# A change to a kernel

A Trainium2 kernel in Tile. Each change is traced through the code before it is run; then its result is given, and at the end why.

## The inputs

From the reference program:

~~~python
D_MODEL = 1024
BATCH = 1
SEQ = 128
DEPTH = 2
DEC_BATCH = 1
DEC_SEQ = 512
PAST_LEN = 128
GRID_W = 64
CONV_W = 512
N_HEADS = 8
HEAD_DIM = 64
ATTN_W = N_HEADS * HEAD_DIM
POOL_W = 512
POOL_SIZES = (2, 4, 8, 16)
POOL_GROUP = POOL_W // len(POOL_SIZES)
N_BRANCH = 3
BRANCH_W = 512
WIN_H_MAX = 8
WIN_W = 16
Q_BLK_W = 16
K_BAND_W = Q_BLK_W + WIN_W
CTX_Q_BLOCK = 128
D_FF = 2816
CONV_K = 3
EPS = 1e-6
IN_W = 3 * CONV_W + 3 * ATTN_W + POOL_W + N_BRANCH * D_MODEL
kernel_name = "hybrid_diffusion_prefix_trunk_step"
F32 = jnp.float32
_drawn_inputs = setup_inputs
def setup_inputs(seed: int = 0) -> dict:
    key = jax.random.key(seed)
    ks = jax.random.split(key, 24)
    nrm = jax.random.normal
    D = D_MODEL
    return {
        "x_prompt": nrm(ks[0], (BATCH, SEQ, D), F32),
        "x_sample": nrm(ks[1], (DEC_BATCH, DEC_SEQ, D), F32),
        "cache_kv": nrm(ks[2], (DEC_BATCH, DEPTH, 2, N_HEADS, PAST_LEN, HEAD_DIM), F32),
        "c": nrm(ks[3], (DEC_BATCH, D), F32),
        "c_ctx": nrm(ks[4], (D,), F32),
        "w_mod": nrm(ks[5], (DEPTH, D, 6 * D), F32) * (0.5 * D ** -0.5),
        "b_mod": nrm(ks[6], (DEPTH, 6 * D), F32) * 0.02,
        "g_norm1": 1.0 + 0.02 * nrm(ks[7], (DEPTH, D), F32),
        "g_norm2": 1.0 + 0.02 * nrm(ks[8], (DEPTH, D), F32),
        "w_in": nrm(ks[9], (DEPTH, D, IN_W), F32) * D ** -0.5,
        "conv_w": nrm(ks[10], (DEPTH, CONV_K, CONV_W), F32) * CONV_K ** -0.5,
        "rpb": nrm(ks[11], (DEPTH, N_HEADS, 2 * WIN_H_MAX - 1, 2 * WIN_W - 1), F32) * 0.1,
        "pool_w": nrm(ks[12], (DEPTH, len(POOL_SIZES), POOL_GROUP, POOL_GROUP), F32) * POOL_GROUP ** -0.5,
        "pool_scale": 1.0 + 0.02 * nrm(ks[13], (DEPTH, POOL_W), F32),
        "w_branch": nrm(ks[14], (DEPTH, N_BRANCH, BRANCH_W, D), F32) * BRANCH_W ** -0.5,
        "w_out": nrm(ks[15], (DEPTH, D, D), F32) * D ** -0.5,
        "ffn_w_up": nrm(ks[16], (DEPTH, D, 2 * D_FF), F32) * D ** -0.5,
        "ffn_conv": nrm(ks[17], (DEPTH, CONV_K, D_FF), F32) * CONV_K ** -0.5,
        "ffn_w_down": nrm(ks[18], (DEPTH, D_FF, D), F32) * D_FF ** -0.5,
        "g_final": 1.0 + 0.02 * nrm(ks[19], (D,), F32),
    }
def setup_inputs(seed=0):
    import zlib
    import numpy as np
    out = dict(_drawn_inputs(seed))
    spreads = {}
    factors = {'cache_kv': 3.418,
     'g_norm1': 2.813,
     'g_norm2': 6.731,
     'rpb': 23.856,
     'pool_scale': 8.0,
     'g_final': 8.174}
    for name, (base, spread) in spreads.items():
        noise = np.random.default_rng([zlib.crc32(name.encode()), seed]).standard_normal(out[name].shape)
        drawn = base * np.exp(spread * noise) if base else spread * noise
        out[name] = __import__('jax').numpy.asarray(drawn.astype(out[name].dtype))
    for name, factor in factors.items():
        out[name] = (out[name] * factor).astype(out[name].dtype)
    return out
~~~

## The kernel

This version passes the check below.

~~~python
from contextlib import ExitStack
import numpy as np
import concourse.bacc as bacc
import concourse.bass as bass
import concourse.tile as tile
from concourse import mybir
from concourse._compat import with_exitstack
from concourse.bass_utils import run_bass_kernel_spmd
F32 = mybir.dt.float32
F32R = mybir.dt.float32r
AF = mybir.ActivationFunctionType
ALU = mybir.AluOpType
P = 128
D = 1024
KD = D // P
L = 2
NLAT = 512
NCTX = 128
N = NLAT + NCTX
HALF = 320
HL = 256
HC = 64
DFF = 2816
KF = DFF // P
EPS = 1e-6
BIG = 1e30
BAND = (0, 8, 24, 32)
VAR = (0, 1, 1, 2)
NTMP = 8
NRAW = 3
NW = 2
NLEAD = 2
FTAGS = [("qk", 10)] * 10 + [("vm", 9)] * 9 + [("yc", 8)] * 3
VECN = {"b_mod": 48, "g1": 8, "g2": 8, "conv_w": 12, "ffn_conv": 66, "pool_scale": 4, "g_final": 8}
VEC = {}
NVEC = 0
for _name, _n in VECN.items():
    VEC[_name] = NVEC
    NVEC += _n * (1 if _name == "g_final" else 2)
PARTS = ((0, 11), (11, 22))
KSPLIT = (6, 5)
PADW = 644
LAT0, CTX0 = 1, 515
PPW = 672
PLAT0, PCTX0 = 8, 536
def halves(ap, n):
    return ap.rearrange("p (c n) -> p c n", c=2)
@with_exitstack
def hybrid_kernel(ctx: ExitStack, tc: tile.TileContext, a):
    nc = tc.nc
    const = ctx.enter_context(tc.tile_pool(name="const", bufs=1))
    wp = ctx.enter_context(tc.tile_pool(name="wp", bufs=1))
    act = ctx.enter_context(tc.tile_pool(name="act", bufs=1))
    sm = ctx.enter_context(tc.tile_pool(name="sm", bufs=3))
    psm = ctx.enter_context(tc.tile_pool(name="psm", bufs=3, space=bass.MemoryType.PSUM))
    pss = ctx.enter_context(tc.tile_pool(name="pss", bufs=2, space=bass.MemoryType.PSUM))
    dram = ctx.enter_context(tc.tile_pool(name="dram", bufs=1, space=bass.MemoryType.DRAM))
    ident = const.tile([P, P], F32, name="ident")
    nc.scalar.dma_start(ident, a["ident"])
    mask = const.tile([P, 3, 256], F32, name="mask")
    nc.scalar.dma_start(mask, a["mask"])
    ones = const.tile([P, 1], F32, name="ones")
    nc.vector.memset(ones, 1.0)
    bms = []
    for i in range(2):
        t = const.tile([P, 3, 384], F32, name=f"bm{i}")
        nc.gpsimd.memset(t[:, :, 256:384], 0.0)
        bms.append(t)
    vecs = const.tile([P, NVEC], F32, name="vecs")
    for name, n in VECN.items():
        for l in range(1 if name == "g_final" else L):
            o = VEC[name] + l * n
            nc.scalar.dma_start(vecs[:, o:o + n], a[name] if name == "g_final" else a[name][l])
    def vec(name, l, i, n=1):
        o = VEC[name] + l * VECN[name] + i
        return vecs[:, o:o + n]
    mod = [const.tile([P, 48, 2], F32, name=f"mod{l}") for l in range(L)]
    scale1 = [const.tile([P, 2, 8, 2], F32, name=f"scale1_{l}") for l in range(L)]
    xs = dram.tile([P, KD, N], F32, name="xs")
    count = [0]
    def uid(s):
        count[0] += 1
        return f"{s}_{count[0]}"
    def big(tag, bufs, dt=F32):
        return act.tile([P, N], dt, tag=tag, bufs=bufs, name=uid(tag))
    def tmp(dt=F32, width=N):
        t = act.tile([P, PPW], dt, tag="tmp", bufs=NTMP, name=uid("tmp"))
        return t[:, :width]
    def mmps():
        return psm.tile([P, 2, 512], F32, tag="mm", name=uid("mm"))
    def smps():
        return pss.tile([P, 512], F32, tag="ps", name=uid("ps"))
    def block(src, n=1024):
        raw = wp.tile([P, 1024], F32, tag="raw", bufs=NRAW, name=uid("raw"))
        nc.sync.dma_start(raw[:, :n], src)
        hi = wp.tile([P, 1024], F32R, tag="hi", bufs=NW, name=uid("hi"))
        lo = wp.tile([P, 1024], F32R, tag="lo", bufs=NW, name=uid("lo"))
        nc.scalar.copy(hi[:, :n], raw[:, :n])
        nc.vector.tensor_tensor(lo[:, :n], raw[:, :n], hi[:, :n].bitcast(F32), ALU.subtract)
        return hi, lo
    def cols(blk, k, w=P):
        return blk[0][:, k * w:(k + 1) * w], blk[1][:, k * w:(k + 1) * w]
    def gemm(ps, wts, xt, chunks=(0, 1)):
        n = len(wts)
        for k in range(n):
            (wh, wl), (xh, xl) = wts[k], xt[k]
            for c in chunks:
                nc.tensor.matmul(ps[:, c, :HALF], lhsT=wh, rhs=xh[:, c * HALF:(c + 1) * HALF],
                                 start=(k == 0), stop=False)
            for c in chunks:
                nc.tensor.matmul(ps[:, c, :HALF], lhsT=wh, rhs=xl[:, c * HALF:(c + 1) * HALF],
                                 start=False, stop=False)
            for c in chunks:
                nc.tensor.matmul(ps[:, c, :HALF], lhsT=wl, rhs=xh[:, c * HALF:(c + 1) * HALF],
                                 start=False, stop=(k == n - 1))
    def split(src, hi, lo):
        nc.scalar.copy(hi, src)
        nc.vector.tensor_tensor(lo, src, hi.bitcast(F32), ALU.subtract)
    def load_cond():
        out = []
        for name in ("c", "c_ctx"):
            ts = []
            for i in range(2):
                t = big("yc", 8)
                nc.sync.dma_start(t[:, :512], a[name][:, i * 512:(i + 1) * 512].to_broadcast([P, 512]))
                nc.scalar.activation(t[:, :512], t[:, :512], AF.Silu)
                ts.append(t)
            out.append(ts)
        return out
    def mod_block(l, i, cond):
        raw = wp.tile([P, 1024], F32, tag="raw", bufs=NRAW, name=uid("raw"))
        nc.sync.dma_start(raw, a["w_mod"][l, i])
        acc = sm.tile([P, 2, 2], F32, tag="macc", name=uid("macc"))
        scr = tmp(width=512)
        for s in range(2):
            for hf in range(2):
                nc.vector.scalar_tensor_tensor(
                    scr, raw[:, hf * 512:(hf + 1) * 512], 1.0, cond[s][hf][:, :512],
                    ALU.mult, ALU.mult, accum_out=acc[:, s, hf:hf + 1])
        nc.vector.scalar_tensor_tensor(
            mod[l][:, i, :], acc[:, :, 0], vec("b_mod", l, i), acc[:, :, 1], ALU.add, ALU.add)
    def mod_scale(l, which, k):
        i = (1, 4)[which] * 8 + k
        nc.vector.tensor_scalar(scale1[l][:, which, k, :], mod[l][:, i, :], 1.0,
                                vec(("g1", "g2")[which], l, k), ALU.add, ALU.mult)
    def rstd(x, c):
        sl = slice(c * HALF, (c + 1) * HALF)
        acc = None
        for k in range(KD):
            sq = act.tile([P, 384], F32, tag="s", bufs=4, name=uid("sq"))[:, :HALF]
            nc.scalar.activation(sq, x[k][:, sl], AF.Square)
            if acc is None:
                acc = sq
            else:
                nc.vector.tensor_tensor(acc, acc, sq, ALU.add)
        st = smps()
        blks = (0, 128, 192)
        for b, o in enumerate(blks):
            nc.tensor.matmul(st[:, b:b + 1], lhsT=acc[:, o:o + P], rhs=ones, start=True, stop=True)
        v = sm.tile([P, 3], F32, tag="rv", name=uid("rv"))
        r = sm.tile([P, 3], F32, tag="rr", name=uid("rr"))
        t = sm.tile([P, 3], F32, tag="rt", name=uid("rt"))
        nc.vector.tensor_scalar(v, st[:, :3], 1.0 / D, EPS, ALU.mult, ALU.add)
        nc.scalar.activation(t, v, AF.Sqrt)
        nc.vector.reciprocal(r, t)
        nc.vector.tensor_tensor(t, v, r, ALU.mult)
        nc.vector.tensor_tensor(t, t, r, ALU.mult)
        nc.vector.tensor_scalar(t, t, -0.5, 1.5, ALU.mult, ALU.add)
        nc.vector.tensor_tensor(r, r, t, ALU.mult)
        rb = smps()
        for b, (o, w) in enumerate(((0, 128), (128, 128), (256, 64))):
            nc.tensor.matmul(rb[:, o:o + w], lhsT=r[:, b:b + 1].to_broadcast([P, P]),
                             rhs=ident[:, P - w:], start=True, stop=True)
        return rb
    def norm_half(x, c, l, which, h, before=None):
        rb = rstd(x, c)
        for k in range(KD):
            if before is not None:
                before(k)
            t = act.tile([P, 384], F32, tag="s", bufs=4, name=uid("xr"))[:, :HALF]
            nc.vector.tensor_tensor(t, rb[:, :HALF], x[k][:, c * HALF:(c + 1) * HALF], ALU.mult)
            sh = mod[l][:, (0, 3)[which] * 8 + k, :]
            sc = scale1[l][:, which, k, :]
            for s, (o, w) in enumerate(((0, HL), (HL, HC))):
                if s == 1 or k % 2:
                    nc.vector.tensor_scalar(t[:, o:o + w], t[:, o:o + w], sc[:, s:s + 1], sh[:, s:s + 1],
                                            ALU.mult, ALU.add)
                else:
                    nc.scalar.activation(t[:, o:o + w], t[:, o:o + w], AF.Identity,
                                         bias=sh[:, s:s + 1], scale=sc[:, s:s + 1])
            hh, hl = h[k]
            split(t, hh[:, c * HALF:(c + 1) * HALF], hl[:, c * HALF:(c + 1) * HALF])
    def pair_tiles(n, tag, bufs):
        return [(big(tag, bufs, F32R), big(tag, bufs, F32R)) for _ in range(n)]
    def lat(t):
        return t.rearrange("p (c n) -> p c n", c=2)[:, :, 0:HL]
    def ctxv(t):
        return t.rearrange("p (c n) -> p c n", c=2)[:, :, HL:HALF]
    def h2(t, w):
        return t.rearrange("p (c n) -> p c n", c=2)
    def proj_in(l, i, h):
        blk = block(a["w_in"][l, i])
        ps = mmps()
        gemm(ps, [cols(blk, k) for k in range(KD)], h)
        return ps
    def leading(n, src, h, order=(0, 1)):
        blks = [block(src(i)) for i in range(n)]
        pss_ = [mmps() for _ in range(n)]
        for c in order:
            for b, p in zip(blks, pss_):
                gemm(p, [cols(b, k) for k in range(KD)], h, chunks=(c,))
        return pss_
    def padded():
        t = tmp(width=PADW)
        nc.gpsimd.memset(t[:, 0:1], 0.0)
        nc.gpsimd.memset(t[:, 513:515], 0.0)
        nc.gpsimd.memset(t[:, 643:644], 0.0)
        return t
    def pad_views(t):
        return (h2(t[:, LAT0:LAT0 + NLAT], HL), h2(t[:, CTX0:CTX0 + NCTX], HC))
    def dwconv(t, name, l, i, n):
        acc = tmp(width=PADW)
        w = [vec(name, l, j * n + i) for j in range(3)]
        inner = slice(1, PADW - 1)
        nc.scalar.activation(acc[:, inner], t[:, inner], AF.Copy, scale=w[1])
        nc.vector.scalar_tensor_tensor(acc[:, inner], t[:, 0:PADW - 2], w[0], acc[:, inner], ALU.mult, ALU.add)
        nc.vector.scalar_tensor_tensor(acc[:, inner], t[:, 2:PADW], w[2], acc[:, inner], ALU.mult, ALU.add)
        return acc
    def load_x(src):
        out = []
        for k in range(KD):
            t = big("mx", 8)
            nc.sync.dma_start(t, src[:, k, :])
            out.append(t)
        return out
    def qkv(l, h, more):
        qs, ks = [], []
        def evac_q(ps):
            q = big("qk", 10)
            blocked = q[:, 0:NLAT].rearrange("p (j r i) -> p r j i", j=4, i=16)
            for c in range(2):
                nc.scalar.activation(blocked[:, 4 * c:4 * c + 4],
                                     ps[:, c, 0:HL].rearrange("p (r j i) -> p r j i", j=4, i=16), AF.Copy, scale=-0.125)
            nc.scalar.activation(h2(q[:, NLAT:], HC), ps[:, :, HL:HALF], AF.Copy, scale=-0.125)
            qs.append(q)
        def evac_k(ps):
            t = len(ks)
            kt = big("qk", 10)
            nc.scalar.copy(h2(kt[:, :NLAT], HL), ps[:, :, 0:HL])
            nc.scalar.copy(h2(kt[:, NLAT:], HC), ps[:, :, HL:HALF])
            nc.sync.dma_start(a["o_k"][l, t * P:(t + 1) * P, :], kt[:, NLAT:])
            ks.append(kt)
        for p in leading(NLEAD, lambda i: a["w_in"][l, 12 + i], h):
            evac_q(p)
            more()
        for t in range(NLEAD, 4):
            evac_q(proj_in(l, 12 + t, h))
            more()
        for t in range(4):
            evac_k(proj_in(l, 16 + t, h))
            more()
        vps = [mmps() for _ in range(3)]
        for b in range(4):
            blk = block(a["w_v"][l, b])
            for i in range(5):
                o = vps[i // 2][:, i % 2, :]
                tok = slice(i * P, (i + 1) * P)
                for kk in range(2):
                    k = 2 * b + kk
                    wh, wl = cols(blk, kk, 512)
                    xh, xl = h[k]
                    nc.tensor.matmul(o, lhsT=xh[:, tok], rhs=wh, start=(k == 0), stop=False)
                    nc.tensor.matmul(o, lhsT=xh[:, tok], rhs=wl, start=False, stop=False)
                    nc.tensor.matmul(o, lhsT=xl[:, tok], rhs=wh, start=False, stop=(k == KD - 1))
        vn = []
        for i in range(5):
            t = big("mx", 8)
            (nc.scalar.copy if i % 2 else nc.vector.tensor_copy)(t[:, :512], vps[i // 2][:, i % 2, :])
            vn.append(t)
        vb = [[big("vm", 9) for _ in range(2)] for _ in range(4)]
        vc = big("vm", 9)
        nc.sync.dma_start(vc[0:64, :512], vn[2][0:64, :512])
        nc.sync.dma_start(vc[64:128, :512], vn[4][64:128, :512])
        place = ((0, 0), (0, 64), (1, 0), (1, 64), (2, 64), (3, 0), (3, 64), (4, 0))
        for j in range(4):
            for r in range(8):
                ti, po = place[r]
                po += BAND[j]
                nc.sync.dma_start(vb[j][r // 4][(r % 4) * 32:(r % 4) * 32 + 32, :512], vn[ti][po:po + 32, :512])
        nc.sync.dma_start(a["o_v"][l], vc[:, :512])
        return qs, ks, vb, vc
    def softmax(s_ps, w, bias):
        s = act.tile([P, 384], F32, tag="s", bufs=4, name=uid("s"))
        m = sm.tile([P, 1], F32, tag="m", name=uid("m"))
        z = sm.tile([P, 1], F32, tag="z", name=uid("z"))
        if bias is not None:
            nc.vector.tensor_tensor_reduce(s[:, :w], s_ps[:, :w], bias, 1.0, 3e38, ALU.add, ALU.min, accum_out=m)
            src = s[:, :w]
        else:
            nc.vector.tensor_reduce(m, s_ps[:, :w], axis=mybir.AxisListType.X, op=ALU.min)
            src = s_ps[:, :w]
        nc.scalar.activation(s[:, :w], src, AF.Exp, bias=m, scale=-1.0, accum_out=z)
        nc.vector.reciprocal(z, z)
        nc.vector.tensor_scalar(s[:, :w], s[:, :w], z, None, ALU.mult)
        return s
    def attention(l, qs, ks, vb, vc):
        kc = act.tile([P, 4, P], F32, tag="kc", bufs=1, name=uid("kc"))
        nc.sync.dma_start(kc, a["kc"][l])
        vca = act.tile([P, 512], F32, tag="vca", bufs=1, name=uid("vca"))
        nc.sync.dma_start(vca, a["vc"][l])
        ya = []
        for t in range(4):
            yt = tmp()
            for e in range(2):
                bm = bms[e]
                nc.sync.dma_start(bm[:, :, 0:256], a["bias"][l, 2 * t + e])
                nc.gpsimd.tensor_tensor(bm[:, :, 0:256], mask, bm[:, :, 0:256], ALU.subtract)
            for j in range(4):
                pt = act.tile([P, 3, 2, P], F32, tag="pt", bufs=2, name=uid("pt"))
                for e in range(2):
                    hs = slice(e * 64, e * 64 + 64)
                    sp = smps()
                    q = qs[t][hs, j * P:(j + 1) * P]
                    kb = ks[t][hs, 0:NLAT].rearrange("p (r w) -> p r w", w=64)[:, :, BAND[j]:BAND[j] + 32]
                    nc.tensor.matmul(sp[:, 0:256].rearrange("p (r c) -> p r c", c=32), lhsT=q, rhs=kb,
                                     start=True, stop=True)
                    nc.tensor.matmul(sp[:, 256:384], lhsT=q, rhs=kc[hs, t, :], start=True, stop=True)
                    s = softmax(sp, 384, bms[e][:, VAR[j], :])
                    tp = smps()
                    for b in range(3):
                        nc.tensor.transpose(tp[:, b * P:(b + 1) * P], s[:, b * P:(b + 1) * P], ident)
                    nc.scalar.copy(pt[:, :, e, :], tp[:, :384].rearrange("p (b q) -> p b q", b=3))
                y = smps()
                for b in range(3):
                    v = vb[j][b] if b < 2 else vca
                    nc.tensor.matmul(y[:, 0:256], lhsT=v[:, t * P:(t + 1) * P],
                                     rhs=pt[:, b].rearrange("p e q -> p (e q)"), start=(b == 0), stop=(b == 2))
                for e in range(2):
                    hs = slice(e * 64, e * 64 + 64)
                    nc.vector.tensor_copy(
                        yt[hs].rearrange("p (c n) -> p c n", c=2)[:, :, 0:HL]
                        .rearrange("p c (r w) -> p c r w", w=64)[:, :, :, 16 * j:16 * j + 16],
                        y[hs, e * P:(e + 1) * P].rearrange("p (c r i) -> p c r i", c=2, i=16))
            pt = act.tile([P, 3, 2, P], F32, tag="pt", bufs=2, name=uid("pt"))
            for e in range(2):
                hs = slice(e * 64, e * 64 + 64)
                sp = smps()
                nc.tensor.matmul(sp[:, 0:P], lhsT=qs[t][hs, NLAT:N], rhs=ks[t][hs, NLAT:N], start=True, stop=True)
                s = softmax(sp, P, None)
                tp = smps()
                nc.tensor.transpose(tp[:, 0:P], s[:, 0:P], ident)
                nc.scalar.copy(pt[:, 0, e, :], tp[:, 0:P])
            y = smps()
            nc.tensor.matmul(y[:, 0:256], lhsT=vc[:, t * P:(t + 1) * P],
                             rhs=pt[:, 0].rearrange("p e q -> p (e q)"), start=True, stop=True)
            for e in range(2):
                hs = slice(e * 64, e * 64 + 64)
                nc.vector.tensor_copy(ctxv(yt[hs]), h2(y[hs, e * P:(e + 1) * P], HC))
            yh, yl = big("qk", 10, F32R), big("qk", 10, F32R)
            split(yt, yh, yl)
            ya.append((yh, yl))
        return ya
    def short_conv(l, h):
        out = []
        for t in range(4):
            ps = proj_in(l, 4 + t, h)
            cg = tmp()
            nc.scalar.copy(h2(cg, HALF), ps[:, :, :HALF])
            ps = proj_in(l, 8 + t, h)
            pr = padded()
            for dst, src, g in zip(pad_views(pr), (ps[:, :, 0:HL], ps[:, :, HL:HALF]), (lat(cg), ctxv(cg))):
                nc.vector.tensor_tensor(dst, src, g, ALU.mult)
            cv = dwconv(pr, "conv_w", l, t, 4)
            ps = proj_in(l, t, h)
            y = tmp()
            for dst, src, g in zip((lat(y), ctxv(y)), (ps[:, :, 0:HL], ps[:, :, HL:HALF]), pad_views(cv)):
                nc.vector.tensor_tensor(dst, src, g, ALU.mult)
            yh, yl = big("yc", 8, F32R), big("yc", 8, F32R)
            split(y, yh, yl)
            out.append((yh, yl))
        return out
    def pooling(l, h):
        out = []
        pw = block(a["pool_w"][l], 512)
        for g in range(4):
            ps = proj_in(l, 24 + g, h)
            pz = tmp(width=PPW)
            nc.gpsimd.memset(pz[:, 0:PLAT0], 0.0)
            nc.gpsimd.memset(pz[:, PLAT0 + NLAT:PCTX0], 0.0)
            nc.gpsimd.memset(pz[:, PCTX0 + NCTX:PPW], 0.0)
            nc.scalar.copy(h2(pz[:, PLAT0:PLAT0 + NLAT], HL), ps[:, :, 0:HL])
            nc.scalar.copy(h2(pz[:, PCTX0:PCTX0 + NCTX], HC), ps[:, :, HL:HALF])
            s, y = tmp(width=PPW), tmp(width=PPW)
            src, step, width = pz, 1, PPW
            for _ in range(g + 1):
                width -= step
                nc.vector.tensor_tensor(s[:, :width], src[:, :width], src[:, step:step + width], ALU.add)
                src, step, s, y = s, step * 2, y, s
            s, y = y, s[:, :N]
            cn = tmp()
            nc.sync.dma_start(cn, a["inv_cnt"][g])
            half = step // 2
            for v, o, n in ((lat, PLAT0, NLAT), (ctxv, PCTX0, NCTX)):
                nc.vector.tensor_tensor(v(y), h2(s[:, o - half:o - half + n], n // 2), v(cn), ALU.mult)
                nc.vector.tensor_tensor(v(y), v(y), h2(pz[:, o:o + n], n // 2), ALU.subtract)
            dh, dl = tmp(F32R), tmp(F32R)
            split(y, dh, dl)
            ps = mmps()
            gemm(ps, [cols(pw, g)], [(dh, dl)])
            nc.scalar.activation(h2(y, HALF), ps[:, :, :HALF], AF.Copy, scale=vec("pool_scale", l, g))
            yh, yl = big("yc", 8, F32R), big("yc", 8, F32R)
            split(y, yh, yl)
            out.append((yh, yl))
        return out
    def branch(l, b, h, ys, merged, last=False):
        parts = []
        for mp in range(4):
            blk = block(a["w_branch"][l, b, mp])
            for mi in range(2):
                m = 2 * mp + mi
                ps = proj_in(l, 28 + 8 * b + m, h)
                g = tmp()
                nc.scalar.activation(h2(g, HALF), ps[:, :, :HALF], AF.Sigmoid)
                ps = mmps()
                gemm(ps, [cols(blk, mi * 4 + k) for k in range(4)], ys)
                if b == 0:
                    merged.append(big("mx", 8))
                    nc.vector.tensor_tensor(h2(merged[m], HALF), ps[:, :, :HALF], h2(g, HALF), ALU.mult)
                else:
                    nc.vector.tensor_tensor(h2(g, HALF), ps[:, :, :HALF], h2(g, HALF), ALU.mult)
                    nc.vector.tensor_tensor(merged[m], merged[m], g, ALU.add)
                if last:
                    hi, lo = big("yc", 8, F32R), big("vm", 9, F32R)
                    split(merged[m], hi, lo)
                    parts.append((hi, lo))
        return parts
    def residual(l, x, ps, m, part, chunks=(0, 1)):
        gt = mod[l][:, part * 8 + m, :]
        lo, hi = chunks[0], chunks[-1] + 1
        xv = h2(x[m], HALF)[:, lo:hi]
        for s, sl in enumerate((slice(0, HL), slice(HL, HALF))):
            nc.vector.scalar_tensor_tensor(xv[:, :, sl], ps[:, lo:hi, sl], gt[:, s:s + 1], xv[:, :, sl],
                                           ALU.mult, ALU.add)
    def project(l, x, get, part, xt, n_last):
        for m in range(KD - n_last):
            ps = mmps()
            gemm(ps, get(m), xt)
            residual(l, x, ps, m, part)
        if n_last:
            ms = range(KD - n_last, KD)
            blks = {m: get(m) for m in ms}
            pp = {m: mmps() for m in ms}
            for c in range(2):
                for m in ms:
                    gemm(pp[m], blks[m], xt, chunks=(c,))
                    residual(l, x, pp[m], m, part, chunks=(c,))
    def feed_forward(l, x, h, todo):
        lead = leading(NLEAD, lambda i: a["w_up"][l, i], h)
        cond = load_cond()
        for f0, f1 in PARTS:
            gs = []
            for f in range(f0, f1):
                if f < NLEAD:
                    ps = lead[f]
                else:
                    blk = block(a["w_up"][l, f])
                    ps = mmps()
                    gemm(ps, [cols(blk, k) for k in range(KD)], h)
                u = padded()
                for dst, src in zip(pad_views(u), (ps[:, :, 0:HL], ps[:, :, HL:HALF])):
                    nc.scalar.copy(dst, src)
                cv = dwconv(u, "ffn_conv", l, f, KF)
                nc.scalar.activation(cv[:, 1:PADW - 1], cv[:, 1:PADW - 1], AF.Gelu_apprx_tanh)
                blk = block(a["w_up"][l, KF + f])
                ps = mmps()
                gemm(ps, [cols(blk, k) for k in range(KD)], h)
                y = tmp()
                for dst, src, g in zip((lat(y), ctxv(y)), (ps[:, :, 0:HL], ps[:, :, HL:HALF]), pad_views(cv)):
                    nc.vector.tensor_tensor(dst, src, g, ALU.mult)
                i = 2 * (f - f0)
                gh, gl = big(*FTAGS[i], F32R), big(*FTAGS[i + 1], F32R)
                split(y, gh, gl)
                gs.append((gh, gl))
                for _ in range(3):
                    if todo:
                        todo.pop(0)(cond)
            def wdown(m):
                out = []
                k0 = f0
                for n in KSPLIT:
                    blk = block(a["w_down"][l, m, :, k0 * P:(k0 + n) * P], n * P)
                    out += [cols(blk, k) for k in range(n)]
                    k0 += n
                return out
            project(l, x, wdown, 5, gs, 1 if f1 == KF else 0)
    def mods(l, idx):
        def do(i):
            def go(cond):
                mod_block(l, i, cond)
                if i // 8 in (1, 4):
                    mod_scale(l, i // 32, i % 8)
            return go
        return [do(i) for i in idx]
    def layer(l, x):
        h = pair_tiles(KD, "h", 16)
        todo = []
        cond = None
        if l == 0:
            cond = load_cond()
            start = mods(0, [8 * p + k for k in range(KD) for p in (1, 0)])
            def before(k):
                for f in start[2 * k:2 * k + 2]:
                    f(cond)
            norm_half(x, 0, l, 0, h, before)
            todo = mods(0, range(16, 40))
        else:
            norm_half(x, 0, l, 0, h)
        norm_half(x, 1, l, 0, h)
        if l:
            for k in range(KD):
                nc.sync.dma_start(xs[:, k, :], x[k])
        def more():
            for _ in range(3):
                if todo:
                    todo.pop(0)(cond)
        qs, ks, vb, vc = qkv(l, h, more)
        assert not todo
        ya = attention(l, qs, ks, vb, vc)
        merged = []
        branch(l, 0, h, short_conv(l, h), merged)
        branch(l, 2, h, pooling(l, h), merged)
        mh = branch(l, 1, h, ya, merged, last=True)
        x = load_x(xs if l else a["x"])
        def wout(m):
            blk = block(a["w_out"][l, m])
            return [cols(blk, k) for k in range(KD)]
        project(l, x, wout, 2, mh, NLEAD)
        h = pair_tiles(KD, "h", 16)
        for c in range(2):
            norm_half(x, c, l, 1, h)
        todo = mods(l, range(40, 48)) if l == 0 else []
        if l + 1 < L:
            todo += mods(l + 1, range(48))
        feed_forward(l, x, h, todo)
        assert not todo
        return x
    x = load_x(a["x"])
    for l in range(L):
        x = layer(l, x)
    for c in range(2):
        rb = rstd(x, c)
        for k in range(KD):
            t = act.tile([P, 384], F32, tag="s", bufs=4, name=uid("y"))[:, :HALF]
            nc.vector.scalar_tensor_tensor(t, x[k][:, c * HALF:(c + 1) * HALF], vec("g_final", 0, k), rb[:, :HALF],
                                           ALU.mult, ALU.mult)
            nc.sync.dma_start(a["o_y"][:, k, c * HALF:(c + 1) * HALF], t)
def _blocks(w, n):
    lead, (k, m) = w.shape[:-2], w.shape[-2:]
    w = w.reshape(lead + (k // P, P, m // n, n))
    i = len(lead)
    w = w.transpose(tuple(range(i)) + (i + 2, i + 1, i, i + 3))
    return w.reshape(lead + (m // n, P, k // P * n))
def _vector(v):
    return v.reshape(v.shape[0], -1, P).transpose(0, 2, 1)
def _taps(w):
    return w.reshape(L, 3, -1, P).transpose(0, 3, 1, 2).reshape(L, P, -1)
def _tokens(lat, ctx):
    both = np.concatenate([lat.reshape(2, HL, D), ctx.reshape(2, HC, D)], axis=1).reshape(N, D)
    return both.T.reshape(KD, P, N).transpose(1, 0, 2)
def _window_index():
    j = np.array([0, 1, 3])
    cs = np.clip(j * 16 - 8, 0, 32)
    qc = j[:, None] * 16 + np.arange(16)
    kc = cs[:, None] + np.arange(32)
    start = np.clip(qc - 8, 0, 48)
    valid = (kc[:, None, :] >= start[:, :, None]) & (kc[:, None, :] < start[:, :, None] + 16)
    dc = np.clip(kc[:, None, :] - qc[:, :, None] + 15, 0, 30)
    dr = np.arange(8)[None, :] - np.arange(8)[:, None] + 7
    shape = (8, 16, 3, 8, 32)
    dr = np.broadcast_to(dr[:, None, None, :, None], shape)
    dc = np.broadcast_to(dc.transpose(1, 0, 2)[None, :, :, None, :], shape)
    valid = np.broadcast_to(valid.transpose(1, 0, 2)[None, :, :, None, :], shape)
    return dr.reshape(P, 3, 256), dc.reshape(P, 3, 256), np.where(valid, 0.0, BIG).astype(np.float32).reshape(P, 3, 256)
def _inv_counts():
    out = np.zeros((4, N), np.float32)
    for g, w in enumerate((2, 4, 8, 16)):
        cnt = []
        for n in (NLAT, NCTX):
            t = np.arange(n)
            cnt.append(np.clip(t - w // 2 + w, 0, n) - np.clip(t - w // 2, 0, n))
        inv = [(np.float32(1) / c.astype(np.float32)).reshape(2, -1) for c in cnt]
        out[g] = np.concatenate(inv, axis=1).reshape(N)
    return np.broadcast_to(out[:, None, :], (4, P, N))
def kernel(x_prompt, x_sample, cache_kv, c, c_ctx, w_mod, b_mod, g_norm1, g_norm2, w_in, conv_w, rpb, pool_w,
           pool_scale, w_branch, w_out, ffn_w_up, ffn_conv, ffn_w_down, g_final):
    x_prompt, x_sample, cache_kv, rpb, w_branch = (np.asarray(t) for t in (x_prompt, x_sample, cache_kv, rpb, w_branch))
    w_in = np.asarray(w_in)
    dr, dc, mask = _window_index()
    v0 = 3 * 512 + 2 * 512
    ins = {
        "x": _tokens(x_sample[0], x_prompt[0]),
        "c": np.asarray(c).reshape(1, D),
        "c_ctx": np.asarray(c_ctx).reshape(1, D),
        "w_mod": np.asarray(w_mod).transpose(0, 2, 1).reshape(L, 48, P, D),
        "b_mod": _vector(np.asarray(b_mod)),
        "g1": _vector(np.asarray(g_norm1)),
        "g2": _vector(np.asarray(g_norm2)),
        "conv_w": _taps(np.asarray(conv_w)),
        "ffn_conv": _taps(np.asarray(ffn_conv)),
        "pool_scale": _vector(np.asarray(pool_scale)),
        "g_final": _vector(np.asarray(g_final).reshape(1, D))[0],
        "w_in": _blocks(w_in, P),
        "w_v": w_in[:, :, v0:v0 + 512].reshape(L, 4, 2, P, 512).transpose(0, 1, 3, 2, 4).reshape(L, 4, P, 1024),
        "w_branch": _blocks(w_branch, P).reshape(L, 3, 4, 2, P, 512).transpose(0, 1, 2, 4, 3, 5).reshape(L, 3, 4, P, 1024),
        "w_out": _blocks(np.asarray(w_out), P),
        "w_up": _blocks(np.asarray(ffn_w_up), P),
        "w_down": _blocks(np.asarray(ffn_w_down), P),
        "pool_w": np.asarray(pool_w).transpose(0, 2, 1, 3).reshape(L, P, 512),
        "kc": cache_kv[0, :, 0].transpose(0, 1, 3, 2).reshape(L, 4, P, P).transpose(0, 2, 1, 3),
        "vc": cache_kv[0, :, 1].transpose(0, 2, 1, 3).reshape(L, P, 512),
        "bias": rpb[:, :, dr, dc],
        "mask": mask,
        "inv_cnt": _inv_counts(),
        "ident": np.eye(P, dtype=np.float32),
    }
    outs = {"o_y": (P, KD, N), "o_k": (L, 512, P), "o_v": (L, P, 512)}
    nc = bacc.Bacc("TRN2", target_bir_lowering=False, num_devices=1)
    arrays, aps = {}, {}
    for name, v in ins.items():
        v = np.ascontiguousarray(v)
        arrays["in_" + name] = v
        aps[name] = nc.dram_tensor("in_" + name, v.shape, mybir.dt.from_np(v.dtype), kind="ExternalInput").ap()
    for name, shape in outs.items():
        aps[name] = nc.dram_tensor(name, shape, F32, kind="ExternalOutput").ap()
    with tile.TileContext(nc) as tc:
        hybrid_kernel(tc, aps)
    r = run_bass_kernel_spmd(nc, [arrays], core_ids=[0]).results[0]
    y = r["o_y"].transpose(2, 1, 0).reshape(2, HALF, D)
    y_sample = np.ascontiguousarray(y[:, :HL]).reshape(1, NLAT, D)
    y_prompt = np.ascontiguousarray(y[:, HL:]).reshape(1, NCTX, D)
    k = r["o_k"].reshape(L, 8, 64, NCTX).transpose(0, 1, 3, 2)
    v = r["o_v"].reshape(L, NCTX, 8, 64).transpose(0, 2, 1, 3)
    kv = np.ascontiguousarray(np.stack([k, v], axis=1))[None]
    return y_prompt, y_sample, kv
~~~

## The check

Each version is built for the chip and then run in the instruction-level simulator with its race detector on. The run must end, and the outputs must be finite and agree with the reference within bounds. A version can fail by a data race, a semaphore race, a deadlock, NaN or inf, wrong values, a read of memory that it has not written, or a refusal by the build. The simulator fills memory that was never written with NaN and refuses most reads of bytes that still belong to an earlier tile. Tile gives a tile its slot at its first write; tiles of one tag take their slots in the order in which the code first writes them, while other ready work may be reordered; a deadlock over slots is found when the kernel is built.

## Change 1, to the kernel above

~~~diff
--- before.py
+++ after.py
@@ -26,7 +26,7 @@
 BIG = 1e30
 BAND = (0, 8, 24, 32)
 VAR = (0, 1, 1, 2)
-NTMP = 8
+NTMP = 5
 NRAW = 3
 NW = 2
 NLEAD = 2
@@ -127,16 +127,19 @@
                 ts.append(t)
             out.append(ts)
         return out
-    def mod_block(l, i, cond):
-        raw = wp.tile([P, 1024], F32, tag="raw", bufs=NRAW, name=uid("raw"))
-        nc.sync.dma_start(raw, a["w_mod"][l, i])
+    def mod_block(l, i, cond, first):
         acc = sm.tile([P, 2, 2], F32, tag="macc", name=uid("macc"))
-        scr = tmp(width=512)
-        for s in range(2):
-            for hf in range(2):
-                nc.vector.scalar_tensor_tensor(
-                    scr, raw[:, hf * 512:(hf + 1) * 512], 1.0, cond[s][hf][:, :512],
-                    ALU.mult, ALU.mult, accum_out=acc[:, s, hf:hf + 1])
+        for hf in range(2):
+            if first:
+                raw = big("vm", 9)
+            else:
+                raw = act.tile([P, 768], F32, tag="pt", bufs=2, name=uid("mraw"))
+            raw = raw[:, :512]
+            nc.sync.dma_start(raw, a["w_mod"][l, i, :, hf * 512:(hf + 1) * 512])
+            for s in range(2):
+                scr = big("yt", 1)
+                nc.vector.scalar_tensor_tensor(scr[:, :512], raw, 1.0, cond[s][hf][:, :512],
+                                               ALU.mult, ALU.mult, accum_out=acc[:, s, hf:hf + 1])
         nc.vector.scalar_tensor_tensor(
             mod[l][:, i, :], acc[:, :, 0], vec("b_mod", l, i), acc[:, :, 1], ALU.add, ALU.add)
     def mod_scale(l, which, k):
@@ -233,7 +236,7 @@
             nc.sync.dma_start(t, src[:, k, :])
             out.append(t)
         return out
-    def qkv(l, h, more):
+    def qkv(l, h):
         qs, ks = [], []
         def evac_q(ps):
             q = big("qk", 10)
@@ -252,13 +255,10 @@
             ks.append(kt)
         for p in leading(NLEAD, lambda i: a["w_in"][l, 12 + i], h):
             evac_q(p)
-            more()
         for t in range(NLEAD, 4):
             evac_q(proj_in(l, 12 + t, h))
-            more()
         for t in range(4):
             evac_k(proj_in(l, 16 + t, h))
-            more()
         vps = [mmps() for _ in range(3)]
         for b in range(4):
             blk = block(a["w_v"][l, b])
@@ -310,13 +310,13 @@
         nc.sync.dma_start(vca, a["vc"][l])
         ya = []
         for t in range(4):
-            yt = tmp()
+            yt = big("yt", 1)
             for e in range(2):
                 bm = bms[e]
                 nc.sync.dma_start(bm[:, :, 0:256], a["bias"][l, 2 * t + e])
                 nc.gpsimd.tensor_tensor(bm[:, :, 0:256], mask, bm[:, :, 0:256], ALU.subtract)
             for j in range(4):
-                pt = act.tile([P, 3, 2, P], F32, tag="pt", bufs=2, name=uid("pt"))
+                pt = act.tile([P, 768], F32, tag="pt", bufs=2, name=uid("pt")).rearrange("p (b e q) -> p b e q", b=3, e=2)
                 for e in range(2):
                     hs = slice(e * 64, e * 64 + 64)
                     sp = smps()
@@ -341,7 +341,7 @@
                         yt[hs].rearrange("p (c n) -> p c n", c=2)[:, :, 0:HL]
                         .rearrange("p c (r w) -> p c r w", w=64)[:, :, :, 16 * j:16 * j + 16],
                         y[hs, e * P:(e + 1) * P].rearrange("p (c r i) -> p c r i", c=2, i=16))
-            pt = act.tile([P, 3, 2, P], F32, tag="pt", bufs=2, name=uid("pt"))
+            pt = act.tile([P, 768], F32, tag="pt", bufs=2, name=uid("pt")).rearrange("p (b e q) -> p b e q", b=3, e=2)
             for e in range(2):
                 hs = slice(e * 64, e * 64 + 64)
                 sp = smps()
@@ -403,12 +403,12 @@
             for v, o, n in ((lat, PLAT0, NLAT), (ctxv, PCTX0, NCTX)):
                 nc.vector.tensor_tensor(v(y), h2(s[:, o - half:o - half + n], n // 2), v(cn), ALU.mult)
                 nc.vector.tensor_tensor(v(y), v(y), h2(pz[:, o:o + n], n // 2), ALU.subtract)
-            dh, dl = tmp(F32R), tmp(F32R)
+            dh, dl = big("g", 2, F32R), big("g", 2, F32R)
             split(y, dh, dl)
             ps = mmps()
             gemm(ps, [cols(pw, g)], [(dh, dl)])
             nc.scalar.activation(h2(y, HALF), ps[:, :, :HALF], AF.Copy, scale=vec("pool_scale", l, g))
-            yh, yl = big("yc", 8, F32R), big("yc", 8, F32R)
+            yh, yl = big("vm", 9, F32R), big("vm", 9, F32R)
             split(y, yh, yl)
             out.append((yh, yl))
         return out
@@ -419,7 +419,7 @@
             for mi in range(2):
                 m = 2 * mp + mi
                 ps = proj_in(l, 28 + 8 * b + m, h)
-                g = tmp()
+                g = big("g", 2)
                 nc.scalar.activation(h2(g, HALF), ps[:, :, :HALF], AF.Sigmoid)
                 ps = mmps()
                 gemm(ps, [cols(blk, mi * 4 + k) for k in range(4)], ys)
@@ -456,7 +456,7 @@
                     residual(l, x, pp[m], m, part, chunks=(c,))
     def feed_forward(l, x, h, todo):
         lead = leading(NLEAD, lambda i: a["w_up"][l, i], h)
-        cond = load_cond()
+        cond = load_cond() if todo else None
         for f0, f1 in PARTS:
             gs = []
             for f in range(f0, f1):
@@ -481,9 +481,6 @@
                 gh, gl = big(*FTAGS[i], F32R), big(*FTAGS[i + 1], F32R)
                 split(y, gh, gl)
                 gs.append((gh, gl))
-                for _ in range(3):
-                    if todo:
-                        todo.pop(0)(cond)
             def wdown(m):
                 out = []
                 k0 = f0
@@ -492,11 +489,14 @@
                     out += [cols(blk, k) for k in range(n)]
                     k0 += n
                 return out
+            if f1 == KF:
+                for f in todo:
+                    f(cond)
             project(l, x, wdown, 5, gs, 1 if f1 == KF else 0)
-    def mods(l, idx):
+    def mods(l, idx, first=False):
         def do(i):
             def go(cond):
-                mod_block(l, i, cond)
+                mod_block(l, i, cond, first)
                 if i // 8 in (1, 4):
                     mod_scale(l, i // 32, i % 8)
             return go
@@ -507,7 +507,7 @@
         cond = None
         if l == 0:
             cond = load_cond()
-            start = mods(0, [8 * p + k for k in range(KD) for p in (1, 0)])
+            start = mods(0, [8 * p + k for k in range(KD) for p in (1, 0)], True)
             def before(k):
                 for f in start[2 * k:2 * k + 2]:
                     f(cond)
@@ -519,16 +519,15 @@
         if l:
             for k in range(KD):
                 nc.sync.dma_start(xs[:, k, :], x[k])
-        def more():
-            for _ in range(3):
-                if todo:
-                    todo.pop(0)(cond)
-        qs, ks, vb, vc = qkv(l, h, more)
-        assert not todo
+        qs, ks, vb, vc = qkv(l, h)
+        for f in todo:
+            f(cond)
         ya = attention(l, qs, ks, vb, vc)
         merged = []
-        branch(l, 0, h, short_conv(l, h), merged)
-        branch(l, 2, h, pooling(l, h), merged)
+        yc = short_conv(l, h)
+        yp = pooling(l, h)
+        branch(l, 0, h, yc, merged)
+        branch(l, 2, h, yp, merged)
         mh = branch(l, 1, h, ya, merged, last=True)
         x = load_x(xs if l else a["x"])
         def wout(m):
@@ -542,7 +541,6 @@
         if l + 1 < L:
             todo += mods(l + 1, range(48))
         feed_forward(l, x, h, todo)
-        assert not todo
         return x
     x = load_x(a["x"])
     for l in range(L):
~~~

### Trace

1. The hunks in diff order.
   - `NTMP` goes from 8 to 5, so tag `tmp` has five slots of 672 fp32.
   - `mod_block` gains `first`. Its weights load in two halves of 512 into tag `vm` or `pt`, and its scratch is tag `yt` (1 slot). `macc` keeps its shape.
   - `qkv` loses `more` and three interleaved calls.
   - `attention`: `yt` uses tag `yt`. `pt` is a flat 768 tile rearranged to 3x2x128, in two places.
   - `pooling`: `dh, dl` move to tag `g` (2 slots), `yh, yl` from `yc` to `vm`.
   - `branch`: `g` moves to tag `g`.
   - `feed_forward`: `cond` is loaded only if `todo`. The pops after each `f` go, and all of `todo` runs under `if f1 == KF:` before `project`.
   - `mods` passes `first`. `layer` runs its todo after `qkv` and calls `pooling` before `branch(l, 0, ...)`. An assert goes.

2. Space per partition. `tmp` shrinks by 3 x 2688 = 8064 B. `yt` adds 2560 B and `g` adds 2 x 2560 = 5120 B. The net is 384 B less, and `pt` stays at 3072 B per slot. Space closes.

3. Do five `tmp` slots hold `short_conv`? One trip writes `cg`, `pr`, `cv` and `y`, four tiles. The next `cg` is the fifth. The next `pr` needs the first `cg`, whose last reader is the multiply into `pad_views(pr)`, earlier in the code. In the feed-forward loop a trip has `u`, `cv` and `y`, three tiles. Both fit.

4. Do they hold `pooling`? Trip g=0: `pz` is written, then `s` by one add, then `cn` by DMA, then the second tile as `y`. That is four live. Trip g=3: `pz`, `s` and `y` alternate through four adds, then `cn`, again four. The next `pz` is the fifth, and the following tile takes the slot of a tile whose readers are all in the earlier trip. `dh` and `dl` now take both `g` slots and are released by `gemm(ps, [cols(pw, g)], [(dh, dl)])`. In `branch` each trip has one `g`. No cycle.

5. Tag `vm`, 9 slots. At layer 0 start, 16 first-mode blocks use two tiles each, 32 in all. Each is read by two vector instructions and released. Then `vb` takes 8 and `vc` 1, nine live until the end of `attention`. `pooling` writes 8 afterwards, read until `branch(l, 2, h, yp, merged)`. The 8 `lo` tiles of the last branch come later still: the first may use the ninth slot, the others need the pooling tiles, whose readers are all earlier. The feed-forward takes 9 after `wout` has read `mh`. This order can always proceed.

6. Tag `yc`, 8 slots. Layer 0 `cond` holds 4 until the todo loop after `qkv`. `short_conv` then takes all 8, held through `pooling`, which no longer asks for `yc`, and released by `branch(l, 0, h, yc, merged)`. The last branch takes 8. In the feed-forward, `cond` holds 4 and each part 3; the second part's three need slots beyond 7, with one free and the first part's three released by the first `project`. Closed.

7. Tags `pt` and `yt`. Blocks outside first mode load two `pt` tiles, `raw[:, :512]`, inside 768 elements. `yt` has one slot: in `mod_block` each scratch is written by VectorE and never read, and the later `yt` of attention has its last reader in `split(yt, yh, yl)`. The rearrange gives p,b,e,q with 3*2*128 = 768, so `pt[:, :, e, :]` and `pt[:, b]` name the same elements as before. Both transposes and both value matmuls still match.

8. Is the halved dot product right? The DMA takes columns hf*512 to (hf+1)*512 of `w_mod[l, i]`, shape P x 1024. `cond[s][hf]` matches it, and `acc[:, s, hf:hf+1]` is filled for all four (s, hf) pairs before `acc[:, :, 0]` and `acc[:, :, 1]` are added. Every operand is in SBUF. Closed.

9. Who now writes each column of `mod[0]`, and before which reader?
   - Columns 0 to 15: `start`, in `before(k)` during the first `norm_half`. `sh` uses k and `scale1` uses 8+k, both made before the reads of trip k.
   - Columns 16 to 39: `todo = mods(0, range(16, 40))`, run after `qkv`. `wout` reads 16+m through `residual` with part 2, and the second norm reads 24+k and the scale from 32+k. All are later. Good.
   - Columns 40 to 47: `todo = mods(l, range(40, 48)) if l == 0 else []`, passed to `feed_forward`.

10. Run the `PARTS` loop for l = 0. First trip: f0=0, f1=11. The eleven `f` trips no longer pop anything. `if f1 == KF:` asks 11 == 22, false, so no block runs. Then `project(l, x, wdown, 5, gs, 0)` begins with m=0: `residual` takes `gt = mod[l][:, part * 8 + m, :]`, which is column 5*8+0 = 40, and reads `gt[:, s:s + 1]` as the scalar of `scalar_tensor_tensor`. The middle trip m=4 reads column 44, and the last, m=7, column 47. Second trip: f0=11, f1=22, and only now does `todo` write 40 to 47.

11. Can anything else have filled columns 40 to 47? `mod0` is a `const` tile with one slot and its own name. There is no memset on it, and the only writer is the last instruction of `mod_block`, one column per call. Before this point the calls cover 0 to 39. The old loop popped three blocks after each `f`, so column 47 was done after the third trip, ahead of that project. That writer now sits behind its reader, and dependencies follow code order, so the scheduler cannot move it ahead. The eight columns are never-written bytes at the read.

12. Layer 1 for comparison: the l=0 todo also holds `mods(1, range(48))`, all finished in layer 0's second part. Layer 1's `todo` is empty, `cond` is None and the loop has nothing to call. Only layer 0's first down-projection is exposed.

13. Weighing. Slot orders, shapes and space hold. The read of `mod[0]` column 40 happens on every schedule, before any output is formed from it. Those bytes carry the simulator's NaN fill, so NaN would follow into `x`, but the root and earliest event is the read of unwritten memory. The forecast is a failure on that read.

Verdict before the run: it reads memory that it has not written, or goes out of bounds (chance of passing: 3 in 100).

### Result

The version read memory that it had not written, or went out of bounds.

~~~text
RuntimeError: Attempt to read data for sbuf tensor mod0_99 (id: 12) accessed memory that's uninitialized
~~~

## Trying a fix

Steps 10 and 11 hold. `mod0` in the message is the tile whose columns 40 to 47 the first `project` reads before `if f1 == KF:` lets `todo` write them. The list has to run in the first part, whose trip has f0 = 0; one guard serves both layers' entries.

~~~diff
--- before.py
+++ after.py
@@ -490,5 +490,5 @@
                     k0 += n
                 return out
-            if f1 == KF:
+            if f0 == 0:
                 for f in todo:
                     f(cond)
~~~

All of `todo` now precedes the first `residual`, and still runs once. The blocks use `pt`, `yt` and `macc`, none of which the feed-forward holds. In `yc`, `cond` has 4 and the first part 3 of 8 slots; both groups are released before the second part's project. Space is unchanged. The remaining risk is a fault the early stop hid in layer 0's second half or in layer 1; slot orders and arithmetic there look sound. Chance of passing: 92 in 100.

The patched version passed the check.

The pass confirms that columns 40 to 47 are written before the feed-forward reads them. It did not time the patch, and the patched version was not run on a chip. The patch cures the fault. "The first `residual`" is the first of the feed-forward: `project` for `w_out` calls `residual` earlier. Not the whole list had to run in the first part: only the eight blocks for columns 40 to 47 had to come before its `project`. Layer 1's 48 blocks lose their place in the second part; a guard for each group would keep it.

## Why change 1 failed

The writer stands behind the reader in code order, so Tile orders the write after the read, and the checker refuses unwritten bytes. The passing kernel at the start was protected by popping three blocks after each `f`, so eight blocks were done by the third trip.

On a chip. It would be harmed too (not run): by the code, the first down-projection of layer 0 would be scaled by leftover SBUF bytes and added into `x`.

The trace in hindsight. The forecast was right. Step 10 decided it, by running the first `PARTS` trip to column 40, and step 11 excluded every other writer. Step 1 is false in a side detail: "An assert goes", while the diff removes two `assert not todo` lines, one after `qkv` and one after `feed_forward`. The message confirms the tile, though not the column. The failing run tested the slot arguments of steps 3 to 7 in the build, where a deadlock over slots would have been found, and in the simulation only up to the refused read. The patched version's pass supports them to the end, with the blocks ahead of the first down-projection.

To carry over. When work is moved to a later point in the code, list which bytes each moved call writes and find the first reader of each in code order, running the loops around it from their first trip with their real bounds.
